# A change to a kernel

A Trainium2 kernel in Tile. Each change is traced through the code before it is run; then its result is given, and at the end why.

## The inputs

From the reference program:

~~~python
D_MODEL = 2048
BATCH = 1
SEQ = 256
DEPTH = 1
W_RWKV = D_MODEL // 4
HEAD_DIM_RWKV = 64
N_HEADS_RWKV = W_RWKV // HEAD_DIM_RWKV
LORA_DECAY = 64
LORA_ICLR = 64
LORA_VRES = 32
LORA_GATE = 128
RWKV_GN_EPS = 64e-5
W_GDN = D_MODEL // 4
HEAD_DIM_GDN = 128
N_HEADS_GDN = W_GDN // HEAD_DIM_GDN
CONV_WIDTH = 4
GDN_CHUNK = 64
W_DIFF = D_MODEL // 2
HEAD_DIM_DIFF = 64
N_HEADS_DIFF = W_DIFF // (2 * HEAD_DIM_DIFF)
Q_BLOCK = 128
RWKV_COLS = 3 * W_RWKV + LORA_DECAY + LORA_ICLR + LORA_GATE
GDN_COLS = 4 * W_GDN + 2 * N_HEADS_GDN
DIFF_COLS = 3 * W_DIFF
N_IN = RWKV_COLS + GDN_COLS + DIFF_COLS
MIX_WIDTH = W_RWKV + W_GDN + W_DIFF
FFN_HIDDEN = -(-8 * D_MODEL // (3 * 256)) * 256
NORM_EPS = 1e-6
kernel_name = "hybrid_rwkv7_gdn_diffattn_block"
_first_inputs = setup_inputs
_narrow_inputs = setup_inputs
~~~

The reference program's inputs, by name, type and shape:

~~~text
x: float32 [1, 256, 2048]
attn_norm_w: float32 [1, 2048]
w_in: float32 [1, 2048, 6920]
w_vres_a: float32 [0, 2048, 32]
mu_rwkv: float32 [1, 1792]
mu_vres: float32 [0, 32]
rwkv_w0: float32 [1, 512]
rwkv_w_lora_b: float32 [1, 64, 512]
rwkv_a0: float32 [1, 512]
rwkv_a_lora_b: float32 [1, 64, 512]
rwkv_g_lora_b: float32 [1, 128, 512]
rwkv_v0: float32 [0, 512]
rwkv_v_lora_b: float32 [0, 32, 512]
rwkv_k_k: float32 [1, 512]
rwkv_k_a: float32 [1, 512]
rwkv_r_k: float32 [1, 8, 64]
rwkv_ln_w: float32 [1, 512]
rwkv_ln_b: float32 [1, 512]
gdn_conv_w: float32 [1, 4, 1536]
gdn_A_log: float32 [1, 4]
gdn_dt_bias: float32 [1, 4]
gdn_norm_w: float32 [1, 128]
diff_q_norm_w: float32 [1, 64]
diff_k_norm_w: float32 [1, 64]
diff_lambda_q1: float32 [1, 64]
diff_lambda_k1: float32 [1, 64]
diff_lambda_q2: float32 [1, 64]
diff_lambda_k2: float32 [1, 64]
diff_subln_w: float32 [1, 128]
w_out: float32 [1, 2048, 2048]
ffn_norm_w: float32 [1, 2048]
w_ffn_in: float32 [1, 2048, 11264]
w_ffn_out: float32 [1, 5632, 2048]
~~~

## The kernel

This version passes the check below. Parts that the changes do not touch are left out, as marked.

~~~python
from contextlib import ExitStack
import numpy as np
import concourse.bass as bass
import concourse.tile as tile
from concourse import mybir
F32 = mybir.dt.float32
F32R = mybir.dt.float32r
AF = mybir.ActivationFunctionType
ALU = mybir.AluOpType
AX = mybir.AxisListType
PSUM = bass.MemoryType.PSUM
P = 128
T = 256
D = 2048
KT = D // P
H_RW, N_RW = 8, 64
H_G = 4
H_D = 8
FFN = 5632
NH = FFN // P
COL_RW = 0
COL_G = 1792
COL_D = 3848
EPS = 1e-6
GN_EPS = 64e-5
CDEC = float(np.exp(-0.5))
OSPLIT = 8
TOKB = 4
NORM_AT = 8
AY = 2
WARM = 5
FIRST = 8
FAR = 8
START = ((0, 1), (1, 1)) + tuple((k, 2) for k in range(2, 16, 2))
SET_NLE = "natural_log_exp_and_others"
SET_SIG = "sigmoid_and_others"
SET_SILU = "silu_and_others"
VCOLS = {}
def _vec_layout():
    off = 0
    for name, n in (
        ("attn_w", 16), ("ffn_w", 16), ("mu", 14), ("w0", 4), ("a0", 4), ("k_k", 4), ("k_a", 4),
        ("r_k", 4), ("ln_w", 4), ("ln_b", 4), ("conv", 48), ("qn", 1), ("kn", 1), ("gn", 1),
        ("sub", 1), ("lq1", 1), ("lk1", 1), ("lq2", 1), ("lk2", 1), ("alog", 4), ("dtb", 4),
    ):
        VCOLS[name] = (off, n)
        off += n
    return off
NV = _vec_layout()
CCOLS = {}
def _constants():
    parts = []
    off = 0
    def add(name, a):
        nonlocal off
        CCOLS[name] = (off, a.shape[1])
        off += a.shape[1]
        parts.append(a.astype(np.float32))
    i = np.arange(P)
    add("ident", np.eye(P))
    add("blk", (i[:, None] // 64 == i[None, :] // 64) * 1.0)
    add("triu", (i[:, None] <= i[None, :]) * 1.0)
    s = i % 64
    t = np.arange(64)
    add("maskA", np.concatenate([(s[:, None] <= t[None, :]) * 1.0, (s[:, None] < t[None, :]) * 1.0], 1))
    add("maskG", np.where(i[:, None] <= i[None, :], 0.0, -30000.0))
    add("maskD", np.concatenate([np.zeros((P, P)), np.where(i[None, :] <= i[:, None], 0.0, -1e30)], 1))
    add("ones", np.ones((P, P)))
    sc = np.ones((P, T))
    sc[:, ::64] = 0.0
    add("scan", sc)
    add("eps", np.tile(np.array([[EPS, GN_EPS, np.log(P ** -0.5)]]), (P, 1)))
    return np.ascontiguousarray(np.concatenate(parts, 1))
CONST = _constants()
EYE32 = np.ascontiguousarray(np.tile(np.eye(32, dtype=np.float32).reshape(1, 32, 32), (64, 1, 1)))
class Acts:
    def __init__(self, tc):
        self.tc, self.nc = tc, tc.nc
        self.cur, self.pre, self.members = None, None, []
    def _dep(self, frm, to):
        self.tc.add_manual_dep(
            frm, to.name,
            mybir.DependencyInfo(mybir.DependencyClass.NoSync, mybir.DependencyReason.DATA),
            reason="table window")
    def window(self, name):
        if name == self.cur:
            return
        ins = self.nc.scalar.preload_act_table_set(name)
        ins = getattr(ins, "ins", ins)
        for m in self.members:
            self._dep(ins, m)
        if self.pre is not None:
            self._dep(ins, self.pre)
        self.cur, self.pre, self.members = name, ins, []
    def __call__(self, out, in_, func, **kw):
        r = self.nc.scalar.activation(out, in_, func, **kw)
        i = getattr(r, "ins", r)
        self._dep(i, self.pre)
        self.members.append(i)
        return r
def trunk(tc, A, out, dbg=None):
    nc = tc.nc
    V, S, G, TE = nc.vector, nc.scalar, nc.gpsimd, nc.tensor
    act = Acts(tc)
    def show(name, ap):
        if dbg is not None:
            dbg(tc, name, ap)
    def pool(name, bufs=1, side="left", space=None):
        kw = {} if space is None else {"space": space}
        if space is None:
            kw["side"] = side
        cm = tc.tile_pool(name=name, bufs=bufs, **kw)
        return cm, cm.__enter__()
    def close(cm):
        cm.__exit__(None, None, None)
    cm_const, pc = pool("const")
    cm_mm, mm_pool = pool("mm", 4, space=PSUM)
    cm_rwp, rw_ps = pool("rwps", 2, space=PSUM)
    cm_gdp, gd_ps = pool("gdps", 2, space=PSUM)
    uid = [0]
    def nm(s):
        uid[0] += 1
        return f"{s}_{uid[0]}"
    def mmbank():
        return mm_pool.tile([P, 512], F32, tag="mm", name=nm("mm"))
    def rwbank():
        return rw_ps.tile([P, 512], F32, tag="rw", name=nm("rw"))
    def gdbank():
        return gd_ps.tile([P, 512], F32, tag="gd", name=nm("gd"))
    tog = [0]
    def anybank():
        tog[0] ^= 1
        return rwbank() if tog[0] else gdbank()
    cst = pc.tile([P, CONST.shape[1]], F32, name="cst")
    vec = pc.tile([P, NV], F32, name="vec")
    def C(name):
        o, n = CCOLS[name]
        return cst[:, o:o + n]
    def vcol(name, j=0, n=1):
        o, _ = VCOLS[name]
        return vec[:, o + j:o + j + n]
    ident = C("ident")
    eps_c = C("eps")[:, 0:1]
    gneps_c = C("eps")[:, 1:2]
    lnsc_c = C("eps")[:, 2:3]
    lora = pc.tile([P, 512], F32, name="lora")
    glora = pc.tile([P, 512], F32, name="glora")
    drv = pc.tile([P, 64], F32, name="drv")
    omu, oka, qw8, sw8, nlam, negA = (drv[:, 0:14], drv[:, 14:18], drv[:, 18:19], drv[:, 19:20],
                                      drv[:, 20:21], drv[:, 21:25])
    lamt = drv[:, 25:29]
    ab = drv[:, 32:48].rearrange("p (c k) -> p c k", k=8)
    ones1 = pc.tile([P, P], F32R, name="ones1")
    rst = pc.tile([P, 12], F32, name="rst")
    rs1, lnr1, rsq64, ss2, rs2 = rst[:, 0:2], rst[:, 2:4], rst[:, 4:6], rst[:, 6:8], rst[:, 8:10]
    ssq = pc.tile([P, 8], F32, name="ssq")
    cm_raw, p_raw = pool("raw", 4)
    cm_hi, p_hi = pool("hi", 4)
    cm_lo, p_lo = pool("lo", 4)
    LA = 3
    units = []
    def unit(w, cols, k0, nk):
        wv = w.rearrange("(k p) c -> p k c", p=P)
        units.append(([wv[:, k0:k0 + nk, c:c + n] for c, n in cols], nk, [n for _, n in cols]))
        return len(units) - 1
    raws, staged = {}, {}
    state = {"fetched": 0, "next": 0}
    def fetch_upto(i):
        while state["fetched"] <= min(i, len(units) - 1):
            u = state["fetched"]
            srcs, nk, ns = units[u]
            n = sum(ns)
            if u < 2 * len(START):
                raw = p_x.tile([P, 1024], F32, tag="raw", name=nm("raw"), bufs=FIRST + 1)
            elif u >= plan["far"]:
                raw = pf.tile([P, 1024], F32, tag="raw", name=nm("raw"), bufs=FAR + 1)
            else:
                raw = p_raw.tile([P, 1024], F32, tag="raw", name=nm("raw"))
            r = raws[u] = raw[:, :nk * n]
            o = 0
            for src, n_ in zip(srcs, ns):
                nc.sync.dma_start(r.rearrange("p (k c) -> p k c", c=n)[:, :, o:o + n_], src)
                o += n_
            state["fetched"] += 1
    def stage_upto(i):
        fetch_upto(min(i + FIRST - LA, 2 * len(START) - 1))
        fetch_upto(i + FAR - LA if i >= plan["far"] else i)
        while state["next"] <= min(i, len(units) - 1):
            u = state["next"]
            srcs, nk, ns = units[u]
            n = sum(ns)
            hi = p_hi.tile([P, 1024], F32R, tag="hi", name=nm("hi"))
            lo = p_lo.tile([P, 1024], F32R, tag="lo", name=nm("lo"))
            r, h, l = raws.pop(u), hi[:, :nk * n], lo[:, :nk * n]
            S.copy(h, r)
            V.tensor_tensor(l, r, h.bitcast(F32), op=ALU.subtract)
            staged[u] = (h.rearrange("p (k c) -> p k c", c=n), l.rearrange("p (k c) -> p k c", c=n))
            state["next"] += 1
    def take(u):
        stage_upto(u + LA)
        return staged.pop(u)
    w_in, w_out, w_fi, w_fo = A["w_in"], A["w_out"], A["w_ffn_in"], A["w_ffn_out"]
    def chunk(w, col, k0=0, k1=KT, koff=0):
        return [(unit(w, [(col, 512)], koff + k, 2), k, 2) for k in range(k0, k1, 2)]
    HALF = (24, 20)
    plan = {"rk": [], "lora": []}
    for k, n in START:
        plan["rk"].append((unit(w_in, [(512, 512)], k, n), k, n))
        plan["lora"].append((unit(w_in, [(1536, 256), (COL_G + 2048, 8)], k, n), k, n))
    for name, col in (("rr", 0), ("rv", 1024)):
        plan[name] = chunk(w_in, col)
    for i, name in ((3, "gz"), (0, "gq"), (1, "gk"), (2, "gv")):
        plan[name] = chunk(w_in, COL_G + 512 * i)
    for g in range(2):
        for j in range(3):
            plan["d", g, j] = chunk(w_in, COL_D + 1024 * j + 512 * g)
    for n in range(4):
        plan["oA", n] = chunk(w_out, 512 * n, 0, OSPLIT)
    for n in range(4):
        plan["oB", n] = chunk(w_out, 512 * n, OSPLIT, KT)
    h0 = 0
    plan["ffn"] = []
    plan["far"] = len(units) + LA + 1
    for nh in HALF:
        ins_ = [(chunk(w_fi, (h0 + c) * P), chunk(w_fi, FFN + (h0 + c) * P)) for c in range(0, nh, 4)]
        outs_ = [chunk(w_fo, 512 * n, 0, nh, h0) for n in range(4)]
        plan["ffn"].append((h0, nh, ins_, outs_))
        h0 += nh
    jobs = []
    def spawn(gen, steps=0):
        jobs.append(gen)
        for _ in range(steps):
            advance(gen)
        return gen
    def advance(gen):
        if gen not in jobs:
            return False
        try:
            next(gen)
            return True
        except StopIteration:
            jobs.remove(gen)
            return False
    def finish(gen):
        while gen in jobs:
            tick()
    def tick():
        for g in list(jobs):
            advance(g)
    def after(first, then):
        first, then = getattr(first, "ins", first), getattr(then, "ins", then)
        act._dep(then, first)
    def products(banks, ul, i, xs, n=512, parts=False):
        u, k0, nk = ul[i]
        wh, wl = take(u)
        if parts:
            seq = [(t, k, p_) for k in range(nk) for p_ in range(3) for t in range(2)]
        else:
            seq = [(t, k, p_) for t in range(2) for k in range(nk) for p_ in (0, 2, 1)]
        seen = [0, 0]
        for t, k, p_ in seq:
            seen[t] += 1
            xh, xl = xs(k0 + k)
            state["mm"] = TE.matmul(banks[t][:, 0:n], lhsT=(xl if p_ == 1 else xh)[:, t * P:(t + 1) * P],
                                    rhs=(wl if p_ == 2 else wh)[:, k, :], start=(i == 0 and seen[t] == 1),
                                    stop=(i == len(ul) - 1 and seen[t] == 3 * nk))
    def proj(ul, xs):
        banks = [mmbank(), mmbank()]
        for i in range(len(ul)):
            products(banks, ul, i, xs)
            tick()
        return banks
    def rsq(out_, in_, scale=1.0, bias=None, b2=None):
        act(out_, in_, AF.Ln, scale=scale, bias=eps_c[:in_.shape[0]] if bias is None else bias)
        if b2 is None:
            act(out_, out_, AF.Exp, scale=-0.5)
        else:
            act(out_, out_, AF.Exp, scale=-0.5, bias=b2)
    cm_hT, p_hT = pool("hT")
    hTh = p_hT.tile([P, KT, T], F32R, name="hTh")
    hTl = p_hT.tile([P, KT, T], F32R, name="hTl")
    xs1 = pc.tile([P, T], F32, name="xs1")
    def hx(k):
        return hTh[:, k, :], hTl[:, k, :]
    cm_x, p_x = pool("xp", side="right")
    x_in = A["x"].rearrange("(t p) d -> t p d", p=P)
    xT_in = A["xT"].rearrange("(k p) t -> p k t", p=P)
    V.memset(xs1, 0.0)
    b = rwbank()
    for _ in range(WARM):
        TE.matmul(b[:, 0:T], lhsT=xs1[:, 0:P], rhs=xs1, start=True, stop=True)
    nc.scalar.dma_start(vec, A["vecs"])
    act.window(SET_NLE)
    def load_x():
        xTs = {}
        def fetch_x(q):
            if q < len(START):
                k0, n = START[q]
                xTs[q] = p_x.tile([P, 2, T], F32, tag="xT", name=nm("xT"), bufs=FIRST // 2 + 1)
                (nc.sync if q else nc.scalar).dma_start(xTs[q][:, 0:n, :], xT_in[:, k0:k0 + n, :])
                fetch_upto(2 * q + 1)
        for q in range(FIRST // 2):
            fetch_x(q)
        for q, (k0, n) in enumerate(START):
            fetch_x(q + FIRST // 2)
            xT = xTs.pop(q)
            xsq = p_x.tile([P, 2, T], F32, tag="xsq", name=nm("xsq"), bufs=2)
            for j in range(n):
                k = k0 + j
                S.activation(hTh[:, k, :], xT[:, j, :], AF.Copy, scale=vcol("attn_w", k))
                V.scalar_tensor_tensor(hTl[:, k, :], xT[:, j, :], vcol("attn_w", k), hTh[:, k, :].bitcast(F32),
                                       op0=ALU.mult, op1=ALU.subtract)
            act(xsq[:, 0:n, :], xT[:, 0:n, :], AF.Square)
            for j in range(n):
                V.tensor_tensor(xs1, xs1, xsq[:, j, :], op=ALU.add)
            if q < 2:
                stage_upto(2 * q + 1)
            if q:
                yield
        nc.sync.dma_start(cst, A["const"])
        yield
        nc.sync.dma_start(lora[0:64, :], A["w_lora_b"])
        nc.sync.dma_start(lora[64:128, :], A["a_lora_b"])
        nc.sync.dma_start(glora, A["g_lora_b"])
    def first_norm():
        b = rwbank()
        for t in range(2):
            after(state["mm"], TE.matmul(b[:, 2 * t:2 * t + 2], lhsT=xs1[:, t * P:(t + 1) * P],
                                         rhs=C("ones")[:, 0:2], start=True, stop=True))
        act(lnr1, b[:, 0:4].rearrange("p (t h) -> p t h", h=2)[:, :, 0], AF.Ln, scale=1.0 / D, bias=eps_c)
        act(rs1, lnr1, AF.Exp, scale=-0.5)
        V.tensor_tensor(rsq64, rs1, rs1, op=ALU.mult)
        V.tensor_scalar(rsq64, rsq64, 1.0 / 64.0, None, op0=ALU.mult)
        V.tensor_scalar(lnr1, lnr1, -0.5, None, op0=ALU.mult)
        yield
        V.tensor_scalar(omu, vcol("mu", 0, 14), -1.0, 1.0, op0=ALU.mult, op1=ALU.add)
        V.tensor_scalar(oka, vcol("k_a", 0, 4), -1.0, 1.0, op0=ALU.mult, op1=ALU.add)
        V.tensor_scalar(qw8, vcol("qn"), 0.125, None, op0=ALU.mult)
        V.tensor_scalar(sw8, vcol("sub"), 0.8, None, op0=ALU.mult)
        V.tensor_copy(ones1, C("ones"))
        V.tensor_tensor(lamt[:, 0:1], vcol("lq1"), vcol("lk1"), op=ALU.mult)
        V.tensor_tensor(lamt[:, 1:2], vcol("lq2"), vcol("lk2"), op=ALU.mult)
        act(negA, vcol("alog", 0, 4), AF.Exp)
        V.tensor_scalar(negA, negA, -1.0, None, op0=ALU.mult)
        b = rwbank()
        after(state["mm"], TE.matmul(b[:, 0:2], lhsT=C("ones"), rhs=lamt[:, 0:2], start=True, stop=True))
        act(lamt[:, 2:4], b[:, 0:2], AF.Exp)
        V.tensor_scalar(nlam, lamt[:, 2:3], -1.0, -0.2, op0=ALU.mult, op1=ALU.add)
        V.tensor_tensor(nlam, nlam, lamt[:, 3:4], op=ALU.add)
        yield from rw_job()
    xl = spawn(load_x(), 1)
    banks_k = [mmbank(), mmbank()]
    banks_lora = [mmbank(), mmbank()]
    for i in range(len(START)):
        tick()
        if i == NORM_AT:
            finish(xl)
            rwj = spawn(first_norm(), 1)
        products(banks_k, plan["rk"], i, hx, parts=True)
        products(banks_lora, plan["lora"], i, hx, 264, parts=True)
    close(cm_x)
    cm_tok, p_tok = pool("tok")
    cm_rq, prq = pool("rwq")
    sgx = prq.tile([P, T], F32, name="sgx")
    bon = prq.tile([P, 4, T], F32, name="bon")
    Yt = prq.tile([P, 2, 512], F32, name="Yt")
    gns = prq.tile([P, 2, 16], F32, name="gns")
    cm_rw, pr = pool("rwp")
    KKR = pr.tile([P, 4, 4, 2, 64], F32, name="KKR")
    AH = pr.tile([P, 4, 2, 4, 128], F32, name="AH")
    KBt = pr.tile([P, 3, 4, 128], F32, name="KBt")
    VU = pr.tile([P, 4, 8, 64], F32, name="VU")
    XT = pr.tile([P, 32, 64], F32, name="XT")
    Pm = pr.tile([P, 32, 32], F32, name="Pm")
# ... lines 375 to 378 left out
    Sbd = pr.tile([P, 4, 128], F32, name="Sbd")
    PC = pr.tile([P, 4, 4], F32, name="PC")
    stmp = pr.tile([P, 4, 64], F32, name="stmp")
    cm_re, pe = pool("rwe", side="right")
    rT = pe.tile([P, 4, T], F32, name="rT")
    kT = pe.tile([P, 4, T], F32, name="kT")
    vT = pe.tile([P, 4, T], F32, name="vT")
    cs = pe.tile([P, 4, T], F32, name="cs")
    Pr = pe.tile([P, 4, 4, 65], F32, name="Pr")
    Pi = pe.tile([P, 4, T], F32, name="Pi")
    aT = pe.tile([P, 4, T], F32, name="aT")
    kk = pe.tile([P, 4, T], F32, name="kk")
    tmp4 = pe.tile([P, 4, T], F32, name="tmp4")
    KB = pe.tile([P, 4, 4, 2, 64], F32, name="KB")
# ... lines 393 to 401 left out
    def tokens(banks, n=512):
        res = []
        for t in range(2):
            tk = p_tok.tile([P, 512], F32, tag="tok", name=nm("tok"), bufs=TOKB)
            S.activation(tk[:, 0:n], banks[t][:, 0:n], AF.Copy, scale=rs1[:, t:t + 1])
            res.append(tk)
        return res
    def turned(toks, i, bank):
        for j in range(2):
            for t in range(2):
                TE.transpose(bank[:, j * T + t * P:j * T + (t + 1) * P],
                             toks[t][:, (2 * i + j) * P:(2 * i + j + 1) * P], ident)
        return bank
    def shift_evac(bank, j, ct, dst):
        src = bank[:, j * T:(j + 1) * T]
        S.activation(dst, src, AF.Copy, scale=omu[:, ct:ct + 1])
        V.scalar_tensor_tensor(dst[:, 1:T], src[:, 0:T - 1], vcol("mu", ct), dst[:, 1:T],
                               op0=ALU.mult, op1=ALU.add)
    def v16(t):
        return t.rearrange("p a (c t) -> p (a c) t", t=64)
# ... lines 422 to 443 left out
    def fill_rw(scr):
        for bl in range(2):
            nc.scalar.dma_start(scr[32 * bl:32 * bl + 32].rearrange("c s t -> s c t"),
                                AHf[64 + 32 * bl:96 + 32 * bl, :, 64 + 32 * bl:96 + 32 * bl])
    def drain_rw(scr2):
        for bl in range(2):
            nc.scalar.dma_start(XT[64 + 32 * bl:96 + 32 * bl, :, 32 * bl:32 * bl + 32],
                                scr2[32 * bl:32 * bl + 32].rearrange("c s t -> s c t"))
# ... lines 452 to 474 left out
        act(Pi, cs, AF.Exp, scale=CDEC)
# ... lines 476 to 494 left out
    def rw_ka():
        for ct in range(4):
            V.tensor_scalar(tmp4[:, ct, :], aT[:, ct, :], vcol("k_a", ct), oka[:, ct:ct + 1],
                            op0=ALU.mult, op1=ALU.add)
        V.tensor_tensor(kT, kT, tmp4, op=ALU.mult)
        yield
        V.tensor_tensor(KBv[:, :, 0, :], v16(kT), v16(Pi), op=ALU.mult)
        V.tensor_tensor(aT, kk, aT, op=ALU.mult)
        yield
        V.tensor_tensor(KKRv[:, :, 1, :], v16(kk), PrV[:, :, 0:64], op=ALU.mult)
        V.scalar_tensor_tensor(KBv[:, :, 1, :], v16(aT), -1.0, v16(Pi), op0=ALU.mult, op1=ALU.mult)
# ... lines 506 to 558 left out
    def rw_recur():
# ... lines 560 to 577 left out
        def hh(par, hp):
            return 2 * hp + par
        def read(c, which, rows):
            b = rwbank()
            for hp in range(4):
                if c > 0:
                    TE.matmul(b[rows, hp * P:(hp + 1) * P], lhsT=KKR[:, hp, c, which, :], rhs=Sbd[:, hp, :],
                              start=(hp == 0), stop=False, skip_group_check=True)
            for h in range(8):
                TE.matmul(b[rows, h * 64:(h + 1) * 64], lhsT=AH[:, c, h % 2, h // 2, 64 * which:64 * which + 64],
                          rhs=VU[:, c, h, :], start=(c == 0 and h == 0), stop=True, skip_group_check=True)
            return b[rows, :]
        up = slice(64, 128)
        for c in range(4):
            yield
            b = read(c, 1, up)
            RH = pr.tile([P, 8, 64], F32, tag="RH", name=nm("RH"), bufs=1)
# ... lines 595 to 621 left out
    def await_(key):
        while key not in ready:
            yield
        return ready.pop(key)
    def rw_job():
        yield from rw_k((yield from await_("rk")))
        yield from rw_lora((yield from await_("lora")))
        yield from rw_ka()
        yield from rw_r((yield from await_("rr")))
        fs = spawn(forward_sub(64, fill_rw, drain_rw, Fa, Fx, Ft, 2))
        yield from rw_v((yield from await_("rv")))
        ready["rw_v"] = True
        while fs in jobs:
            yield
        yield from rw_recur()
# ... lines 637 to 647 left out
    qkv = pg.tile([P, 12, T], F32, name="qkv")
    zs = pg.tile([P, 2, 512], F32, name="zs")
# ... lines 650 to 653 left out
    def conv(toks, ct0):
        for i in range(2):
            yield
            b = turned(toks, i, gdbank())
            for j in range(2):
                ct = ct0 + 2 * i + j
                src = b[:, j * T:(j + 1) * T]
                acc = pg.tile([P, T], F32, tag="cacc", name=nm("cacc"), bufs=2)
# ... lines 662 to 671 left out
    cm_mixrg, p_mixrg = pool("mixrg")
    mixh_a = p_mixrg.tile([P, 8, T], F32R, name="mixh_a")
    mixl_a = p_mixrg.tile([P, 8, T], F32R, name="mixl_a")
    cm_d, pd_ = pool("diff")
    cm_g2, pg2 = pool("gdn2", side="right")
    vtok = pg2.tile([P, 2, 4, 128], F32, name="vtok")
    NT = pg2.tile([P, 2, 4, 128], F32, name="NT")
    AT = pg2.tile([P, 2, 4, 128], F32, name="AT")
    ET = pg2.tile([P, 2, 4, 128], F32, name="ET")
    XG = pg2.tile([P, 8, 128], F32, name="XG")
    XN = pg2.tile([P, 8, 64], F32, name="XN")
    PG = pg2.tile([P, 8, 64], F32, name="PG")
    kdec = pg2.tile([P, 4, 128], F32, name="kdec")
    egc = pg2.tile([P, 4, 128], F32, name="egc")
    sm = pg2.tile([P, 8, 8], F32, name="sm")
    rso = pg2.tile([P, 2, 4], F32, name="rso")
    S1 = ET[:, 0, :, :]
    RG = ET[:, 1, :, :]
# ... lines 690 to 697 left out
    def rw_post():
        for t in range(2):
# ... lines 700 to 704 left out
            sq = p_mixrg.tile([P, 512], F32, tag="sq", name=nm("sq"), bufs=1)
# ... lines 706 to 710 left out
        for i in range(2):
            yield
            b = turned([Yt[:, t, :] for t in range(2)], i, rwbank())
            y2 = p_mixrg.tile([P, 512], F32, tag="y2", name=nm("y2"), bufs=1)
# ... lines 715 to 729 left out
    def gdn_front():
        V.tensor_tensor(ax, ab[:, :, 0:4], vcol("dtb", 0, 4).unsqueeze(1).to_broadcast([P, 2, 4]), op=ALU.add)
        act(ex, ax, AF.Abs)
        act(ex, ex, AF.Exp, scale=-1.0)
        act(ex, ex, AF.Ln, bias=1.0)
        V.scalar_tensor_tensor(sp, ax, 0.0, ex, op0=ALU.max, op1=ALU.add)
        V.tensor_tensor(gg, sp, negA.unsqueeze(1).to_broadcast([P, 2, 4]), op=ALU.mult)
        act(beta, ab[:, :, 4:8], AF.Exp, scale=-1.0)
        V.tensor_scalar(beta, beta, 1.0, None, op0=ALU.add)
        V.reciprocal(beta, beta)
        V.tensor_scalar(nbeta, beta, -1.0, None, op0=ALU.mult)
        def squares(i):
            sq = pg2.tile([P, 512], F32, tag="gsq", name=nm("gsq"), bufs=2)
            sqh = pg2.tile([P, 512], F32R, tag="gsqh", name=nm("gsqh"), bufs=1)
            sql = pg2.tile([P, 512], F32R, tag="gsql", name=nm("gsql"), bufs=1)
            act(sq, qkv[:, 2 * i:2 * i + 2, :].rearrange("p a t -> p (a t)"), AF.Square)
            S.copy(sqh, sq)
            V.tensor_tensor(sql, sq, sqh.bitcast(F32), op=ALU.subtract)
            return sq, sqh, sql
        def l2(i, sqs):
            sq, sqh, sql = sqs
            x2 = qkv[:, 2 * i:2 * i + 2, :].rearrange("p a t -> p (a t)")
            b = gdbank()
            TE.matmul(b, lhsT=ones1, rhs=sqh, start=True, stop=False)
            TE.matmul(b, lhsT=ones1, rhs=sql, start=False, stop=True)
            rsq(sq, b, b2=lnsc_c if i < 2 else None)
            V.tensor_tensor(x2, x2, sq, op=ALU.mult)
# ... lines 757 to 796 left out
        def fill_g(scr):
            for bl in range(4):
                r = slice(32 * bl, 32 * bl + 32)
                nc.scalar.dma_start(scr[8 * bl:8 * bl + 8].rearrange("c s t -> s c t"), NTf[r, :, r])
        def drain_g(scr2):
            for bl in range(4):
                r = slice(32 * bl, 32 * bl + 32)
                nc.scalar.dma_start(XG[r, :, r], scr2[8 * bl:8 * bl + 8].rearrange("c s t -> s c t"))
# ... lines 805 to 827 left out
    def gdn_final():
# ... lines 829 to 866 left out
        for c in range(2):
# ... lines 868 to 895 left out
            sq = pg2.tile([P, 512], F32, tag="gsq", name=nm("gsq"), bufs=2)
# ... lines 897 to 914 left out
    def diff_evac(j, banks, res):
        qns = []
        for t in range(2):
# ... lines 918 to 921 left out
            qn = p_tok.tile([P, 512], F32, tag="tok", name=nm("qn"), bufs=TOKB)
            ss = pd_.tile([P, 8], F32, tag="dss", name=nm("dss"), bufs=2)
# ... lines 924 to 940 left out
    def attention(g, qT, kT_, v_):
        for i in range(2):
            nk = 1 if i == 0 else 2
            W = nk * P
            mask = C("maskD")[:, P:2 * P] if i == 0 else C("maskD")
            s = [pdr.tile([P, 4, T], F32, tag=f"s{m}", name=nm("s"), bufs=1) for m in range(2)]
            st = pdr.tile([P, 2, 4, 4], F32, tag="st", name=nm("st"), bufs=2)
# ... lines 948 to 979 left out
            for k in range(nk):
# ... lines 981 to 983 left out
                pt = pdr.tile([P, 4, P], F32, tag=f"pt{k}", name=nm("pt"), bufs=1)
                S.copy(pt, b.rearrange("p (h t) -> p h t", t=P))
                pts.append(pt)
            yield
            b = anybank()
            for h in range(4):
                for k in range(nk):
                    TE.matmul(b[:, h * P:(h + 1) * P], lhsT=pts[k][:, h, :], rhs=v_[:, k, h * P:(h + 1) * P],
                              start=(k == 0), stop=(k == nk - 1))
            on = pdr.tile([P, 4, P], F32, tag="on", name=nm("on"), bufs=1)
            onf = on.rearrange("p h t -> p (h t)")
            act(onf, b, AF.Square)
            ms = mx[:, :, 1]
            V.tensor_reduce(ms, on, axis=AX.X, op=ALU.add)
            V.tensor_tensor(ms, ms, z[:, :, 2], op=ALU.mult)
            V.tensor_tensor(ms, ms, z[:, :, 2], op=ALU.mult)
            rsq(ms, ms, scale=1.0 / 128.0)
            V.tensor_tensor(ms, ms, z[:, :, 2], op=ALU.mult)
            V.tensor_tensor(on, b.rearrange("p (h t) -> p h t", t=P),
                            ms.unsqueeze(2).to_broadcast([P, 4, P]), op=ALU.mult)
            yield
            yield
            b = anybank()
            for h in range(4):
                TE.transpose(b[:, h * P:(h + 1) * P], on[:, h, :], ident)
            mh = mixh_d[:, 4 * g:4 * g + 4, i * P:(i + 1) * P]
            ml = mixl_d[:, 4 * g:4 * g + 4, i * P:(i + 1) * P]
            bv = b.rearrange("p (h t) -> p h t", t=P)
            S.activation(mh, bv, AF.Copy, scale=sw8)
            V.scalar_tensor_tensor(ml, bv, sw8, mh.bitcast(F32), op0=ALU.mult, op1=ALU.subtract)
    def load_x2():
        for n in range(4):
            for t in range(2):
                nc.sync.dma_start(x2[t][:, 512 * n:512 * (n + 1)], x_in[t][:, 512 * n:512 * (n + 1)])
                yield
    R = {}
    def side_job():
        nonlocal x2, pdr, mixh_d, mixl_d
        rp = spawn(rw_post())
        yield from gdn_front()
        yield from gdn_final()
        while rp in jobs:
            yield
        close(cm_g2)
        close(cm_g)
        R["x2"], p_x2 = pool("x2", side="right")
        x2 = [p_x2.tile([P, D], F32, name=f"xr{t}") for t in range(2)]
        R["dr"], pdr = pool("diffr", side="right")
        mixh_d = pdr.tile([P, 8, T], F32R, name="mixh_d")
        mixl_d = pdr.tile([P, 8, T], F32R, name="mixl_d")
        ready["x2"] = True
        spawn(load_x2())
        for g in range(2):
            ops = yield from await_(("d", g))
            yield from attention(g, *ops)
            ready["att", g] = True
    x2 = pdr = mixh_d = mixl_d = None
    sj = spawn(side_job(), 1)
    for g in range(2):
        ops = []
        for j in range(3):
            banks = proj(plan["d", g, j], hx)
            if j == 2:
                res = pd_.tile([P, 2, 512], F32, tag="dv", name=nm("dv"), bufs=2)
            else:
                res = pd_.tile([P, 4, T], F32, tag=f"dqk{j}", name=nm("dqk"), bufs=2)
            ops.append(res)
            dj = spawn(diff_evac(j, banks, res), 1)
        ready["d", g] = ops
    def mixs(k):
        if k < 8:
            return mixh_a[:, k, :], mixl_a[:, k, :]
        return mixh_d[:, k - 8, :], mixl_d[:, k - 8, :]
    def until(key):
        while key not in ready:
            tick()
    def h2_cols(n):
        for kp in range(2):
            yield
            b = anybank()
            for j in range(2):
                k = 2 * kp + j
# ... lines 1066 to 1068 left out
            for j in range(2):
                k = 4 * n + 2 * kp + j
                src = b[:, j * T:(j + 1) * T]
                S.activation(hTh[:, k, :], src, AF.Copy, scale=vcol("ffn_w", k))
                V.scalar_tensor_tensor(hTl[:, k, :], src, vcol("ffn_w", k), hTh[:, k, :].bitcast(F32),
                                       op0=ALU.mult, op1=ALU.subtract)
    until("x2")
    if OSPLIT > 8:
        until(("att", 0))
    hj = None
    for key in ("oA", "oB"):
        if key == "oB":
            finish(sj)
        for n in range(4):
            banks = proj(plan[key, n], mixs)
            for t in range(2):
                o = x2[t][:, 512 * n:512 * (n + 1)]
                V.tensor_tensor(o, o, banks[t], op=ALU.add)
                if key == "oB":
                    junk = p_tok.tile([P, 512], F32, tag="tok", name=nm("junk"), bufs=TOKB)
                    act(junk, o, AF.Square, accum_out=ssq[:, 4 * t + n:4 * t + n + 1])
            if key == "oB":
                hj = spawn(h2_cols(n))
    V.tensor_reduce(ss2, ssq.rearrange("p (t n) -> p t n", n=4), axis=AX.X, op=ALU.add)
    act(rs2, ss2, AF.Ln, scale=1.0 / D, bias=eps_c)
    act(rs2, rs2, AF.Exp, scale=-0.5)
    show("x1", x2[0])
    show("mixd", mixh_d.bitcast(F32).rearrange("p a t -> p (a t)"))
    show("mixa", mixh_a.bitcast(F32).rearrange("p a t -> p (a t)"))
    close(R["dr"])
    for cm in (cm_d, cm_mixrg, cm_rq, cm_tok):
        close(cm)
    cm_f, pf = pool("ffn")
    act.window(SET_SILU)
    out_v = out.rearrange("(t p) d -> t p d", p=P)
    def hid_cols(sgs, c):
        for i in range(2):
            yield
            b = anybank()
            turned(sgs, i, b)
            h_ = hh_[:, 4 * c + 2 * i:4 * c + 2 * i + 2, :].rearrange("p a t -> p (a t)")
            l_ = hl_[:, 4 * c + 2 * i:4 * c + 2 * i + 2, :].rearrange("p a t -> p (a t)")
            S.copy(h_, b)
            V.tensor_tensor(l_, b, h_.bitcast(F32), op=ALU.subtract)
    for fi, (hh0, nh, ins_, outs_) in enumerate(plan["ffn"]):
        hh_ = pf.tile([P, HALF[0], T], F32R, tag="hidh", name=nm("hidh"))
        hl_ = pf.tile([P, HALF[0], T], F32R, tag="hidl", name=nm("hidl"))
        for c, (ug, uu) in enumerate(ins_):
            bg = proj(ug, hx)
            sgs = []
            for t in range(2):
                sg = pf.tile([P, 512], F32, tag="sg", name=nm("sg"), bufs=4)
                act(sg, bg[t], AF.Silu, scale=rs2[:, t:t + 1])
                sgs.append(sg)
            bu = proj(uu, hx)
            for t in range(2):
                V.tensor_tensor(sgs[t], sgs[t], bu[t], op=ALU.mult)
            spawn(hid_cols(sgs, c))
        for n in range(4):
            banks = proj(outs_[n], lambda k: (hh_[:, k, :], hl_[:, k, :]))
            for t in range(2):
                o = x2[t][:, 512 * n:512 * (n + 1)]
                V.scalar_tensor_tensor(o, banks[t], rs2[:, t:t + 1], o, op0=ALU.mult, op1=ALU.add)
                if fi == len(plan["ffn"]) - 1:
                    nc.scalar.dma_start(out_v[t][:, 512 * n:512 * (n + 1)], o)
    for cm in (cm_f, R["x2"], cm_hT, cm_lo, cm_hi, cm_raw, cm_gdp, cm_rwp, cm_mm, cm_const):
        close(cm)
def _lay(inputs):
    f = {k: np.asarray(v) for k, v in inputs.items()}
    def cols(a):
        return np.ascontiguousarray(a).reshape(-1, P).T
    def pad64(a):
        return np.concatenate([a.reshape(-1), np.zeros(64, a.dtype)]).reshape(P, 1)
    parts = {
# ... lines 1143 to 1148 left out
        "qn": np.tile(f["diff_q_norm_w"][0], 2).reshape(P, 1),
        "kn": np.tile(f["diff_k_norm_w"][0], 2).reshape(P, 1),
# ... lines 1151 to 1153 left out
        "alog": np.tile(f["gdn_A_log"][0].reshape(1, 4), (P, 1)),
        "dtb": np.tile(f["gdn_dt_bias"][0].reshape(1, 4), (P, 1)),
# ... lines 1156 to 1163 left out
def kernel(**inputs):
    import concourse.bacc as _bacc
    from concourse.bass_utils import run_bass_kernel_spmd as _run
    nc = _bacc.Bacc("TRN2", target_bir_lowering=False, num_devices=1)
    arrays, aps = {}, {}
    for name, a in _lay(inputs).items():
        a = np.ascontiguousarray(a)
        arrays[f"in_{name}"] = a
        aps[name] = nc.dram_tensor(f"in_{name}", a.shape, mybir.dt.from_np(a.dtype), kind="ExternalInput").ap()
    out = nc.dram_tensor("out_0", (T, D), F32, kind="ExternalOutput").ap()
# ... lines 1174 to 1178 left out
~~~

## The check

Each version is built for the chip and then run in the instruction-level simulator with its race detector on. The run must end, and the outputs must be finite and agree with the reference within bounds. A version can fail by a data race, a semaphore race, a deadlock, NaN or inf, wrong values, a read of memory that it has not written, or a refusal by the build. The simulator fills memory that was never written with NaN and refuses most reads of bytes that still belong to an earlier tile. Tile gives a tile its slot at its first write; tiles of one tag take their slots in the order in which the code first writes them, while other ready work may be reordered; a deadlock over slots is found when the kernel is built.

## Change 1, to the kernel above

~~~diff
--- before.py
+++ after.py
@@ -29,8 +29,10 @@
 NORM_AT = 8
 AY = 2
 WARM = 5
+AHEAD = 3
 FIRST = 8
-FAR = 8
+PARTS = (8, 8, 8, 8, 8, 4)
+SEVEN = (1, 3, 5)
 START = ((0, 1), (1, 1)) + tuple((k, 2) for k in range(2, 16, 2))
 SET_NLE = "natural_log_exp_and_others"
 SET_SIG = "sigmoid_and_others"
@@ -73,9 +75,26 @@
     return np.ascontiguousarray(np.concatenate(parts, 1))
 CONST = _constants()
 EYE32 = np.ascontiguousarray(np.tile(np.eye(32, dtype=np.float32).reshape(1, 32, 32), (64, 1, 1)))
+class Queue:
+    def __init__(self, tc, eng):
+        self.tc, self.eng, self.on, self.last = tc, eng, False, None
+    def __getattr__(self, name):
+        call = getattr(self.eng, name)
+        def queued(*a, **kw):
+            r = call(*a, **kw)
+            ins = getattr(r, "ins", r)
+            if self.on:
+                if self.last is not None:
+                    self.tc.add_manual_dep(
+                        ins, self.last.name,
+                        mybir.DependencyInfo(mybir.DependencyClass.NoSync, mybir.DependencyReason.DATA),
+                        reason="order of the source")
+                self.last = ins
+            return r
+        return queued
 class Acts:
-    def __init__(self, tc):
-        self.tc, self.nc = tc, tc.nc
+    def __init__(self, tc, eng):
+        self.tc, self.nc, self.eng = tc, tc.nc, eng
         self.cur, self.pre, self.members = None, None, []
     def _dep(self, frm, to):
         self.tc.add_manual_dep(
@@ -93,15 +112,15 @@
             self._dep(ins, self.pre)
         self.cur, self.pre, self.members = name, ins, []
     def __call__(self, out, in_, func, **kw):
-        r = self.nc.scalar.activation(out, in_, func, **kw)
+        r = self.eng.activation(out, in_, func, **kw)
         i = getattr(r, "ins", r)
         self._dep(i, self.pre)
         self.members.append(i)
         return r
 def trunk(tc, A, out, dbg=None):
     nc = tc.nc
-    V, S, G, TE = nc.vector, nc.scalar, nc.gpsimd, nc.tensor
-    act = Acts(tc)
+    V, S, G, TE = Queue(tc, nc.vector), Queue(tc, nc.scalar), nc.gpsimd, Queue(tc, nc.tensor)
+    act = Acts(tc, S)
     def show(name, ap):
         if dbg is not None:
             dbg(tc, name, ap)
@@ -116,7 +135,7 @@
     cm_const, pc = pool("const")
     cm_mm, mm_pool = pool("mm", 4, space=PSUM)
     cm_rwp, rw_ps = pool("rwps", 2, space=PSUM)
-    cm_gdp, gd_ps = pool("gdps", 2, space=PSUM)
+    cm_gdp, gd_ps = pool("gdps", 1, space=PSUM)
     uid = [0]
     def nm(s):
         uid[0] += 1
@@ -125,9 +144,12 @@
         return mm_pool.tile([P, 512], F32, tag="mm", name=nm("mm"))
     def rwbank():
         return rw_ps.tile([P, 512], F32, tag="rw", name=nm("rw"))
-    def gdbank():
-        return gd_ps.tile([P, 512], F32, tag="gd", name=nm("gd"))
-    tog = [0]
+    tog = [0, 0]
+    def gdbank(i=None):
+        if i is None:
+            tog[1] ^= 1
+            i = tog[1]
+        return gd_ps.tile([P, 512], F32, tag=f"gd{i}", name=nm("gd"))
     def anybank():
         tog[0] ^= 1
         return rwbank() if tog[0] else gdbank()
@@ -143,8 +165,6 @@
     eps_c = C("eps")[:, 0:1]
     gneps_c = C("eps")[:, 1:2]
     lnsc_c = C("eps")[:, 2:3]
-    lora = pc.tile([P, 512], F32, name="lora")
-    glora = pc.tile([P, 512], F32, name="glora")
     drv = pc.tile([P, 64], F32, name="drv")
     omu, oka, qw8, sw8, nlam, negA = (drv[:, 0:14], drv[:, 14:18], drv[:, 18:19], drv[:, 19:20],
                                       drv[:, 20:21], drv[:, 21:25])
@@ -172,8 +192,6 @@
             n = sum(ns)
             if u < 2 * len(START):
                 raw = p_x.tile([P, 1024], F32, tag="raw", name=nm("raw"), bufs=FIRST + 1)
-            elif u >= plan["far"]:
-                raw = pf.tile([P, 1024], F32, tag="raw", name=nm("raw"), bufs=FAR + 1)
             else:
                 raw = p_raw.tile([P, 1024], F32, tag="raw", name=nm("raw"))
             r = raws[u] = raw[:, :nk * n]
@@ -184,7 +202,7 @@
             state["fetched"] += 1
     def stage_upto(i):
         fetch_upto(min(i + FIRST - LA, 2 * len(START) - 1))
-        fetch_upto(i + FAR - LA if i >= plan["far"] else i)
+        fetch_upto(i)
         while state["next"] <= min(i, len(units) - 1):
             u = state["next"]
             srcs, nk, ns = units[u]
@@ -202,7 +220,6 @@
     w_in, w_out, w_fi, w_fo = A["w_in"], A["w_out"], A["w_ffn_in"], A["w_ffn_out"]
     def chunk(w, col, k0=0, k1=KT, koff=0):
         return [(unit(w, [(col, 512)], koff + k, 2), k, 2) for k in range(k0, k1, 2)]
-    HALF = (24, 20)
     plan = {"rk": [], "lora": []}
     for k, n in START:
         plan["rk"].append((unit(w_in, [(512, 512)], k, n), k, n))
@@ -218,14 +235,7 @@
         plan["oA", n] = chunk(w_out, 512 * n, 0, OSPLIT)
     for n in range(4):
         plan["oB", n] = chunk(w_out, 512 * n, OSPLIT, KT)
-    h0 = 0
-    plan["ffn"] = []
-    plan["far"] = len(units) + LA + 1
-    for nh in HALF:
-        ins_ = [(chunk(w_fi, (h0 + c) * P), chunk(w_fi, FFN + (h0 + c) * P)) for c in range(0, nh, 4)]
-        outs_ = [chunk(w_fo, 512 * n, 0, nh, h0) for n in range(4)]
-        plan["ffn"].append((h0, nh, ins_, outs_))
-        h0 += nh
+    plan["first"] = chunk(w_fi, 0), chunk(w_fi, FFN)
     jobs = []
     def spawn(gen, steps=0):
         jobs.append(gen)
@@ -279,7 +289,10 @@
     cm_hT, p_hT = pool("hT")
     hTh = p_hT.tile([P, KT, T], F32R, name="hTh")
     hTl = p_hT.tile([P, KT, T], F32R, name="hTl")
-    xs1 = pc.tile([P, T], F32, name="xs1")
+    cm_l, p_l = pool("lora")
+    lora = p_l.tile([P, 512], F32, name="lora")
+    glora = p_l.tile([P, 512], F32, name="glora")
+    xs1 = p_l.tile([P, T], F32, name="xs1")
     def hx(k):
         return hTh[:, k, :], hTl[:, k, :]
     cm_x, p_x = pool("xp", side="right")
@@ -1096,40 +1109,221 @@
     show("mixd", mixh_d.bitcast(F32).rearrange("p a t -> p (a t)"))
     show("mixa", mixh_a.bitcast(F32).rearrange("p a t -> p (a t)"))
     close(R["dr"])
-    for cm in (cm_d, cm_mixrg, cm_rq, cm_tok):
+    for cm in (cm_d, cm_mixrg, cm_rq, cm_tok, cm_l):
         close(cm)
     cm_f, pf = pool("ffn")
     act.window(SET_SILU)
     out_v = out.rearrange("(t p) d -> t p d", p=P)
+    V.on = S.on = TE.on = True
+    NS = len(SEVEN)
+    sums_h = pf.tile([P, NS, 4, P], F32R, name="sums_h")
+    sums_l = pf.tile([P, NS, 4, P], F32R, name="sums_l")
+    dif_h = pf.tile([P, KT // 2 - NS, 2, P], F32R, name="dif_h")
+    dif_l = pf.tile([P, KT // 2 - NS, 2, P], F32R, name="dif_l")
+    wv_i = w_fi.rearrange("(k p) c -> p k c", p=P)
+    wv_o = w_fo.rearrange("(k p) c -> p k c", p=P)
+    queue = []
+    def plan_in(c):
+        ul = []
+        for q in range(KT // 2):
+            srcs = [[wv_i[:, k, c * 512:(c + 1) * 512], wv_i[:, k, FFN + c * 512:FFN + (c + 1) * 512]]
+                    for k in (2 * q, 2 * q + 1)]
+            queue.append(("S" if q in SEVEN else "N", srcs))
+            ul.append((len(queue) - 1, q))
+        return ul
+    def plan_out(n, h0, nh):
+        ul = []
+        for k in range(0, nh, 2):
+            queue.append(("P", [[wv_o[:, h0 + k + j, 512 * n:512 * (n + 1)] for j in range(2)]]))
+            ul.append((len(queue) - 1, k))
+        return ul
+    work = []
+    h0 = 0
+    for pi, nh in enumerate(PARTS):
+        ins_ = [None if h0 + c == 0 else plan_in((h0 + c) // 4) for c in range(0, nh, 4)]
+        work.append((nh, ins_, [plan_out(n, h0, nh) for n in range(4)]))
+        h0 += nh
+    turn = {"raw": 0, "hi": 0, "lo": 0}
+    homes = {"raw": (p_raw, F32, AHEAD), "hi": (p_hi, F32R, 4), "lo": (p_lo, F32R, 4)}
+    def buf(kind):
+        first, dt, more = homes[kind]
+        turn[kind] += 1
+        if turn[kind] % 2:
+            return first.tile([P, 1024], dt, tag=kind, name=nm(kind))
+        return pf.tile([P, 1024], dt, tag=kind, name=nm(kind), bufs=more)
+    loaded, ready_w = {}, {}
+    at = {"load": 0, "stage": 0}
+    def load_upto(i):
+        while at["load"] <= min(i, len(queue) - 1):
+            tiles = []
+            for two in queue[at["load"]][1]:
+                r = buf("raw")
+                for j, src in enumerate(two):
+                    nc.sync.dma_start(r[:, 512 * j:512 * (j + 1)], src)
+                tiles.append(r)
+            loaded[at["load"]] = tiles
+            at["load"] += 1
+    def split(r, n=1024):
+        h, l = buf("hi"), buf("lo")
+        S.copy(h[:, 0:n], r[:, 0:n])
+        return h, l, lambda: V.tensor_tensor(l[:, 0:n], r[:, 0:n], h[:, 0:n].bitcast(F32), op=ALU.subtract)
+    def half(hl, j):
+        return hl[0][:, 512 * j:512 * (j + 1)], hl[1][:, 512 * j:512 * (j + 1)]
+    def stage(i):
+        load_upto(i + 2)
+        while at["stage"] <= min(i, len(queue) - 1):
+            u = at["stage"]
+            kind, r = queue[u][0], loaded.pop(u)
+            if kind != "S":
+                parts_ = [split(t) for t in r]
+                for x in parts_:
+                    x[2]()
+                ready_w[u] = [half(x, j) for x in parts_ for j in range(2)]
+            else:
+                b11, b12 = r[0][:, 0:512], r[0][:, 512:1024]
+                b22 = r[1][:, 512:1024]
+                s1, s0 = split(r[1]), split(r[0], 512)
+                ta = pf.tile([P, 1024], F32, tag="ta", name=nm("ta"), bufs=1)
+                tb = pf.tile([P, 2, 512], F32, tag="tb", name=nm("tb"), bufs=1)
+                V.tensor_tensor(ta[:, 0:512], b22, b12, op=ALU.subtract)
+                V.tensor_tensor(ta[:, 512:1024], ta[:, 0:512], b11, op=ALU.add)
+                s0[2]()
+                s1[2]()
+                sa = split(ta)
+                V.tensor_tensor(tb, r[1].rearrange("p (a c) -> p a c", c=512),
+                                ta[:, 512:1024].unsqueeze(1).to_broadcast([P, 2, 512]), op=ALU.subtract)
+                sb = split(tb.rearrange("p a c -> p (a c)"))
+                sa[2]()
+                sb[2]()
+                ready_w[u] = {"b11": half(s0, 0), "b21": half(s1, 0), "b22": half(s1, 1), "t3": half(sa, 0),
+                              "t2": half(sa, 1), "t4": half(sb, 0), "t1": half(sb, 1)}
+            at["stage"] += 1
+    def triple(bank, a, w, start, stop):
+        for n, (x, y) in enumerate(((a[0], w[0]), (a[0], w[1]), (a[1], w[0]))):
+            TE.matmul(bank, lhsT=x, rhs=y, start=start and n == 0, stop=stop and n == 2)
+    def tok_half(k, t):
+        return hTh[:, k, t * P:(t + 1) * P], hTl[:, k, t * P:(t + 1) * P]
+    def ext_job():
+        for q in range(KT // 2):
+            x = pf.tile([P, 1024], F32, tag="ta", name=nm("xa"), bufs=1)[:, 0:2 * T].rearrange("p (k t) -> p k t", t=T)
+            s_ = pf.tile([P, 2, 512], F32, tag="tb", name=nm("xs"), bufs=1)[:, 0, :].rearrange("p (k t) -> p k t", t=P)
+            V.tensor_tensor(x, hTh[:, 2 * q:2 * q + 2, :].bitcast(F32), hTl[:, 2 * q:2 * q + 2, :].bitcast(F32),
+                            op=ALU.add)
+            if q in SEVEN:
+                i = SEVEN.index(q)
+                a11, a21, a12, a22 = x[:, 0, 0:P], x[:, 0, P:T], x[:, 1, 0:P], x[:, 1, P:T]
+                V.tensor_tensor(s_[:, 0, :], a21, a22, op=ALU.add)
+                V.tensor_tensor(s_[:, 2, :], a11, a21, op=ALU.subtract)
+                V.tensor_tensor(s_[:, 1, :], s_[:, 0, :], a11, op=ALU.subtract)
+                V.tensor_tensor(s_[:, 3, :], a12, s_[:, 1, :], op=ALU.subtract)
+                h_, l_ = sums_h[:, i], sums_l[:, i]
+            else:
+                i = [k for k in range(KT // 2) if k not in SEVEN].index(q)
+                s_ = s_[:, 0:2, :]
+                V.tensor_tensor(s_, x[:, :, 0:P], x[:, :, P:T], op=ALU.subtract)
+                h_, l_ = dif_h[:, i], dif_l[:, i]
+            S.copy(h_, s_)
+            V.tensor_tensor(l_, s_, h_.bitcast(F32), op=ALU.subtract)
+            yield
     def hid_cols(sgs, c):
         for i in range(2):
             yield
-            b = anybank()
+            b = gdbank(1)
             turned(sgs, i, b)
             h_ = hh_[:, 4 * c + 2 * i:4 * c + 2 * i + 2, :].rearrange("p a t -> p (a t)")
             l_ = hl_[:, 4 * c + 2 * i:4 * c + 2 * i + 2, :].rearrange("p a t -> p (a t)")
             S.copy(h_, b)
             V.tensor_tensor(l_, b, h_.bitcast(F32), op=ALU.subtract)
-    for fi, (hh0, nh, ins_, outs_) in enumerate(plan["ffn"]):
-        hh_ = pf.tile([P, HALF[0], T], F32R, tag="hidh", name=nm("hidh"))
-        hl_ = pf.tile([P, HALF[0], T], F32R, tag="hidl", name=nm("hidl"))
-        for c, (ug, uu) in enumerate(ins_):
-            bg = proj(ug, hx)
-            sgs = []
-            for t in range(2):
-                sg = pf.tile([P, 512], F32, tag="sg", name=nm("sg"), bufs=4)
-                act(sg, bg[t], AF.Silu, scale=rs2[:, t:t + 1])
-                sgs.append(sg)
-            bu = proj(uu, hx)
-            for t in range(2):
-                V.tensor_tensor(sgs[t], sgs[t], bu[t], op=ALU.mult)
+    def first_pair(ul):
+        ug, uu = ul
+        bg = proj(ug, hx)
+        sgs = []
+        for t in range(2):
+            sg = pf.tile([P, 512], F32, tag=f"sg{t}", name=nm("sg"), bufs=2)
+            act(sg, bg[t], AF.Silu, scale=rs2[:, t:t + 1])
+            sgs.append(sg)
+        banks = [mmbank(), mmbank()]
+        for i in range(len(uu)):
+            if i == len(uu) - 1:
+                stage(0)
+            products(banks, uu, i, hx)
+            tick()
+        for t in range(2):
+            V.tensor_tensor(sgs[t], sgs[t], banks[t], op=ALU.mult)
+        return sgs
+    def pair(ul):
+        p2, p5, p4, p3 = mmbank(), mmbank(), mmbank(), mmbank()
+        p1, p6 = rwbank(), rwbank()
+        p7 = gdbank(0)
+        s_units = [q for _, q in ul if q in SEVEN]
+        n_units = [q for _, q in ul if q not in SEVEN]
+        for i, (u, q) in enumerate(ul):
+            stage(u + 1)
+            w = ready_w.pop(u)
+            k0, k1 = 2 * q, 2 * q + 1
+            first, last = i == 0, i == len(ul) - 1
+            if q in SEVEN:
+                e = SEVEN.index(q)
+                s1, s2, s3, s4 = [(sums_h[:, e, j, :], sums_l[:, e, j, :]) for j in range(4)]
+                f7, l7 = q == s_units[0], q == s_units[-1]
+                triple(p1, tok_half(k0, 0), w["b11"], f7, l7)
+                triple(p2, tok_half(k1, 0), w["b21"], first, last)
+                triple(p3, s4, w["b22"], first, last)
+                triple(p7, s3, w["t3"], f7, l7)
+                triple(p6, s2, w["t2"], f7, l7)
+                triple(p5, s1, w["t1"], first, last)
+                triple(p4, tok_half(k1, 1), w["t4"], first, last)
+            else:
+                e = [k for k in range(KT // 2) if k not in SEVEN].index(q)
+                for bank, a, col in ((p2, 0, 0), (p5, 1, 1), (p4, 1, 0), (p3, 2, 1)):
+                    for j, k in enumerate((k0, k1)):
+                        x = (dif_h[:, e, j, :], dif_l[:, e, j, :]) if a == 2 else tok_half(k, a)
+                        triple(bank, x, w[2 * j + col], first and j == 0, last and j == 1)
+            tick()
+            if q == s_units[-1]:
+                c11 = pf.tile([P, 512], F32, tag="sg0", name=nm("sg"), bufs=2)
+                u2 = pf.tile([P, 512], F32, tag="u2", name=nm("u2"), bufs=1)
+                u3 = pf.tile([P, 512], F32, tag="sg1", name=nm("sg"), bufs=2)
+                S.copy(c11, p1)
+                V.tensor_tensor(u2, c11, p6, op=ALU.add)
+                V.tensor_tensor(u3, u2, p7, op=ALU.add)
+        c22 = pf.tile([P, 512], F32, tag="c22", name=nm("c22"), bufs=1)
+        V.tensor_tensor(c11, c11, p2, op=ALU.add)
+        V.tensor_tensor(c22, u3, p5, op=ALU.add)
+        V.tensor_tensor(u2, u2, p5, op=ALU.add)
+        V.tensor_tensor(u3, u3, p4, op=ALU.add)
+        V.tensor_tensor(u2, u2, p3, op=ALU.add)
+        act(c11, c11, AF.Silu, scale=rs2[:, 0:1])
+        act(u3, u3, AF.Silu, scale=rs2[:, 1:2])
+        V.tensor_tensor(c11, c11, u2, op=ALU.mult)
+        V.tensor_tensor(u3, u3, c22, op=ALU.mult)
+        return [c11, u3]
+    for pi, (nh, ins_, outs_) in enumerate(work):
+        hh_ = pf.tile([P, PARTS[0], T], F32R, tag="hidh", name=nm("hidh"), bufs=1)
+        hl_ = pf.tile([P, PARTS[0], T], F32R, tag="hidl", name=nm("hidl"), bufs=1)
+        for c, ul in enumerate(ins_):
+            if ul is None:
+                ej = spawn(ext_job())
+                sgs = first_pair(plan["first"])
+                finish(ej)
+            else:
+                sgs = pair(ul)
             spawn(hid_cols(sgs, c))
         for n in range(4):
-            banks = proj(outs_[n], lambda k: (hh_[:, k, :], hl_[:, k, :]))
+            banks = [mmbank(), mmbank()]
+            ul = outs_[n]
+            for i, (u, k0) in enumerate(ul):
+                stage(u + 1)
+                w = ready_w.pop(u)
+                for t in range(2):
+                    for j in range(2):
+                        a = [h[:, k0 + j, t * P:(t + 1) * P] for h in (hh_, hl_)]
+                        triple(banks[t], a, w[j], i == 0 and j == 0, i == len(ul) - 1 and j == 1)
+                tick()
             for t in range(2):
                 o = x2[t][:, 512 * n:512 * (n + 1)]
                 V.scalar_tensor_tensor(o, banks[t], rs2[:, t:t + 1], o, op0=ALU.mult, op1=ALU.add)
-                if fi == len(plan["ffn"]) - 1:
+                if pi == len(work) - 1:
                     nc.scalar.dma_start(out_v[t][:, 512 * n:512 * (n + 1)], o)
     for cm in (cm_f, R["x2"], cm_hT, cm_lo, cm_hi, cm_raw, cm_gdp, cm_rwp, cm_mm, cm_const):
         close(cm)
~~~

### Trace

1. Hunks in order.
- Constants: AHEAD 3, PARTS (8, 8, 8, 8, 8, 4), SEVEN (1, 3, 5); FAR is gone.
- `Queue` wraps vector, scalar and tensor and adds NoSync edges while `on`; `Acts` calls through it.
- PSUM: gdps becomes bufs=1 with tags gd0 and gd1; `gdbank(i)`.
- lora, glora and xs1 move to pool `p_l`, opened after hT.
- The far raw branch, HALF and the old FFN plan go; `plan["first"]` holds 16 units.
- `cm_l` is closed with the others before pool ffn opens.
- FFN: sums_*, dif_*, new queue/load/stage, `ext_job`, `hid_cols` on gd1, `first_pair`, `pair`, six parts with hidh/hidl at bufs=1.

2. PSUM count. mm 4 + rw 2 + gd0 + gd1 = 8 banks, equal to the 8 banks of 2 KiB the Trainium skill gives. `pair` takes four mm, two rw and gd0; `hid_cols` uses gd1 only. There is no shared bank, so accumulation groups open at once do not clear each other.

3. Edge direction. `_dep(frm, to)` calls `add_manual_dep(frm, to.name)`, and `after(first, then)` calls `_dep(then, first)`, so frm follows to. `Queue` passes `ins, self.last.name`: the new instruction follows the last. This is source order per engine.

4. SBUF in the FFN phase, bytes per partition.
- const, padded: cst 5152, vec 576, drv 256, ones1 512, rst 64, ssq 32 = 6592.
- raw, hi, lo: 49152. hT: 32768. x2: 16384.
- ffn: sums 12288, dif 10240, raw 12288, hi and lo 32768, ta and tb 8192, hid 16384, sg0 and sg1 8192, u2 and c22 4096 = 104448.
- The sum is 209344. The Trainium skill puts about 208 KiB as usable, 212992. It fits by about 3,500.

5. Pool order. `cm_l` is opened after hT and before tok, rwq, mixrg and diff; the close list ends `cm_rq, cm_tok, cm_l`. Left-side nesting holds. xs1, lora and glora have no printed use in the FFN.

6. Raw slots. `stage(i)` calls `load_upto(i + 2)`, so three units of two tiles are live: six tiles. `buf` alternates, giving three in p_raw (4 slots) and three in pf (AHEAD = 3). No load lacks a slot for ever; a slot frees when the splits of the oldest unit end.

7. hi and lo slots. A unit S takes four, a unit N two; 1, 3 and 5 are never neighbours. Two live units take 6 of 8, three per pool. An older unit's tiles wait on matmuls emitted earlier on TE, which do not wait on the later stage. The old units of `plan["first"]` are all staged by the time `stage(0)` runs at i = 7, with one still held. No cycle shows.

8. Bank first-write order in `pair`. First is q = 0, kind N: banks p2, p5, p4, p3, in the order of the four `mmbank()` calls. At q = 1 come p1, then p7, then p6: rw order p1, p6. It matches the creation order.

9. Start and stop flags. p1, p6 and p7 start at q = 1 (`f7`) and stop at q = 5; p2, p5, p4 and p3 start at q = 0 and stop at q = 7. `c11`, `u2` and `u3` read p1, p6 and p7 after q = 5. Each V instruction there has at most one PSUM input: `c11, p6`, `u2, p7`, `c11, p2`.

10. Algebra of SEVEN. t3 = b22 − b12; t2 = t3 + b11; tb = r[1] − t2 gives t4 = b21 − t2 and t1 = b22 − t2 = b12 − b11. s2 = a21 + a22 − a11, s3 = a11 − a21, s4 = a12 − s2. C11 = P1 + P2, C12 = U2 + P5 + P3, C21 = U3 + P4, C22 = U3 + P5: the Winograd form. For kind N, p3 holds (a0 − a1)·up and p5 holds a1·up, so C12 = a0·up. The values are right.

11. Who writes sums and dif before `pair`? `ext_job` yields 8 times, `first_pair` ticks 16 times and `finish(ej)` follows. They are written under the same names.

12. Who writes hh_ before the output products? `spawn(gen, steps=0)` advances nothing. `hid_cols` begins its loop with `yield`, so its first advance writes nothing, the second writes columns 4c and 4c+1, the third 4c+2 and 4c+3.
- Middle part, nh = 8: c = 0 is written during the second `pair`, which ticks 8 times. c = 1 is spawned just before the output loop. Output i = 0 reads hid 0, 1, tick (advance 1); i = 1 reads 2, 3, tick (advance 2 writes 4, 5); i = 2 reads 4, 5, tick (writes 6, 7); i = 3 reads 6, 7. It is just in time.
- First part, nh = 8: the same, since its second chunk is also a `pair`.

13. Last part: 5·8 = 40, so nh = 4 and NH = 44 is reached. ins_ has one entry, c = 0. `hh_ = pf.tile(...)` and `hl_` make new tiles. `pair(ul)` runs; its 8 ticks precede the spawn and cannot advance this job. Then `spawn(hid_cols(sgs, c))`, zero steps. The output loop begins with n = 0, i = 0, k0 = 0: `stage(u + 1)` does not tick, and `a = [h[:, k0 + j, t * P:(t + 1) * P] for h in (hh_, hl_)]` gives hid 0 and 1 of the new tiles to `triple`. Nothing has written them. The tick after only reaches the first `yield`.

14. Does i = 1 fare better? It reads hid 2, 3 after a single advance, still unwritten. Its tick writes hid 0, 1; the tick of n = 1, i = 0 writes hid 2, 3. So all of n = 0 reads unwritten hid.

15. Could dependency tracking repair it? A read traced before the write is a write-after-read: the later write waits for the read. `TE.on` also holds the matmuls ahead of the transposes that `hid_cols` issues later, so no reordering puts the write first. hidh has one slot, whose bytes are those of part 4's hid. The read therefore meets a tile never written, over another tile's bytes. The earlier HALF of 24 and 20 ended with a chunk at hid 20 or 16, needed only many ticks later; that margin is lost for nh = 4.

16. Remaining places. The final output DMA reads o after the last V write to it. `act` in the FFN stays on Silu after `act.window(SET_SILU)`, and the copies name no other table set. No other fault shows.

17. Weighing: steps 13 to 15 occur on every schedule. The build might report it in its own form, such as a slot never granted to a tile whose reader comes first, but the fault itself is a read before any write. The forecast is a failure by reading unwritten hid tiles in the last part.

Verdict before the run: it reads memory that it has not written, or goes out of bounds (chance of passing: 4 in 100).

### Result

The version read memory that it had not written, or went out of bounds.

~~~text
RuntimeError: Attempt to read data for sbuf tensor hidh_1821_9915 (id: 1575) accessed memory that's potentially conflicting with
  - hidh_1605_8851 (line 1302, 
~~~

## Trying a fix

Step 13 found it: `hidh_1821_9915` fits the last part's unwritten `hh_`, and `hidh_1605` the preceding part's tile in the only slot. The message is cut after "line 1302,". The repair must write all four columns before the output loop; other parts have a second chunk.

~~~diff
--- before.py
+++ after.py
@@ -1309,5 +1309,7 @@
             else:
                 sgs = pair(ul)
-            spawn(hid_cols(sgs, c))
+            hidj = spawn(hid_cols(sgs, c))
+        if len(ins_) == 1:
+            finish(hidj)
         for n in range(4):
             banks = [mmbank(), mmbank()]
~~~

With one chunk, `finish(hidj)` emits both halves' transposes, copies and subtractions before the first output product, so every `hh_` and `hl_` column that this part reads is written first. It adds no tile or bank, and both `gdbank(1)` tiles use gd1, free of `pair`. The emitted order has no wait cycle: each second transpose waits on earlier evacuations. Parts of 8 keep their order. A value error or race that the early stop hid remains possible, but the algebra and flags recount correctly. Chance of passing: 88 in 100.

The patched version passed the check.

The run confirms that finishing `hidj` first removes the refused read and that the whole kernel then passes; the patched version was not run on a chip. It cures the fault, with slightly more order than needed. "must write all four columns before the output loop" is too strong: hid 2 and 3 are first read at i = 1, so `spawn(hid_cols(sgs, c), 2)` would do by the code.

## Why change 1 failed

The rule comes from the code: a consumer must be issued after its generator has been advanced past the write. Before the change, HALF of 24 and 20 gave every part several chunks, and many ticks came before the last chunk's columns were read. Run without that refusal, the version would give wrong values: with `TE.on` the transposes follow those matmuls, which would multiply old hidden values.

The trace in hindsight. The forecast was right. Step 13 decided it, with step 15 closing the way out through reordering; both hold. Recounted: 5·8 + 4 = 44 blocks of 128 hidden rows, two units per n in the last part, first write only at the tick of n = 0, i = 1. The space total of step 4 again gives 209344 bytes, about 3,500 below the usable space of about 208 KiB, and the patched version adds no tile to it. The result settles step 17's doubt: the read was refused, and no deadlock over slots was reported. The deciding steps rested on no left-out lines.

To carry over. When a loop over parts is cut into unequal sizes and a stepwise generator writes what the next loop reads, count its advances before the first read for the smallest part, not only for a middle one.
